# A change to a kernel

A Trainium2 kernel in raw Bass. Each change is traced through the code before it is run; then its result is given, and at the end why.

## The inputs

From the reference program:

~~~python
D_MODEL = 1024
BATCH = 1
SEQ = 512
DEPTH = 1
DEC_BATCH = 8
DEC_SEQ = 1
PAST_LEN = 4096
PAGE_SIZE = 128
D_A = D_MODEL
D_B = D_MODEL
GROUP = 128
CONV_A_W = 31
CONV_B_W = 3
CONV_F_W = 3
D_FF = 2816
D_IN = 2 * D_A + 3 * D_B + 2 * D_MODEL
RMS_EPS = 1e-6
LN_EPS = 1e-5
kernel_name = "hybrid_conformer_shortconv_convffn_step"
_drawn_inputs = setup_inputs
def setup_inputs(seed: int = 0) -> dict:
    key = jax.random.key(seed)
    ks = jax.random.split(key, 24)
    f32 = jnp.float32
    nrm = lambda k, shape, s: (jax.random.normal(k, shape, f32) * s)
    return {
        "x_prompt": nrm(ks[0], (BATCH, SEQ, D_MODEL), 1.0),
        "x_sample": nrm(ks[1], (DEC_BATCH, DEC_SEQ, D_MODEL), 1.0),
        "state_conv_a": nrm(ks[2], (DEPTH, DEC_BATCH, CONV_A_W - 1, D_A), 0.5),
        "state_conv_b": nrm(ks[3], (DEPTH, DEC_BATCH, CONV_B_W - 1, D_B), 0.5),
        "state_conv_ffn": nrm(ks[4], (DEPTH, DEC_BATCH, CONV_F_W - 1, D_FF), 1.0),
        "g_mix": 1.0 + nrm(ks[5], (DEPTH, D_MODEL), 0.02),
        "w_in": nrm(ks[6], (DEPTH, D_MODEL, D_IN), D_MODEL ** -0.5),
        "conv_a_w": nrm(ks[7], (DEPTH, CONV_A_W, D_A), CONV_A_W ** -0.5),
        "conv_a_b": nrm(ks[8], (DEPTH, D_A), 0.02),
        "ln_a_g": 1.0 + nrm(ks[9], (DEPTH, D_A), 0.02),
        "ln_a_b": nrm(ks[10], (DEPTH, D_A), 0.02),
        "w_a_out": nrm(ks[11], (DEPTH, D_A, D_MODEL), D_A ** -0.5),
        "conv_b_w": nrm(ks[12], (DEPTH, CONV_B_W, D_B), CONV_B_W ** -0.5),
        "w_b_out": nrm(ks[13], (DEPTH, D_B, D_MODEL), D_B ** -0.5),
        "w_o": nrm(ks[14], (DEPTH, D_MODEL, D_MODEL), D_MODEL ** -0.5),
        "g_ffn": 1.0 + nrm(ks[15], (DEPTH, D_MODEL), 0.02),
        "w_up": nrm(ks[16], (DEPTH, D_MODEL, 2 * D_FF), D_MODEL ** -0.5),
        "conv_f_w": nrm(ks[17], (DEPTH, CONV_F_W, D_FF), CONV_F_W ** -0.5),
        "w_down": nrm(ks[18], (DEPTH, D_FF, D_MODEL), D_FF ** -0.5),
        "g_final": 1.0 + nrm(ks[19], (D_MODEL,), 0.02),
    }
def setup_inputs(seed=0):
    import zlib
    import numpy as np
    out = dict(_drawn_inputs(seed))
    spreads = {}
    factors = {'conv_a_b': 4.754, 'ln_a_g': 7.707, 'ln_a_b': 8.0, 'g_ffn': 2.911, 'g_final': 2.836}
    for name, (base, spread) in spreads.items():
        noise = np.random.default_rng([zlib.crc32(name.encode()), seed]).standard_normal(out[name].shape)
        drawn = base * np.exp(spread * noise) if base else spread * noise
        out[name] = __import__('jax').numpy.asarray(drawn.astype(out[name].dtype))
    for name, factor in factors.items():
        out[name] = (out[name] * factor).astype(out[name].dtype)
    return out
~~~

## The kernel

This version passes the check below. Parts that the changes do not touch are left out, as marked.

~~~python
from contextlib import ExitStack
import concourse.bass as bass
from concourse import mybir
P = 128
ALU = mybir.AluOpType
ACT = mybir.ActivationFunctionType
F32 = mybir.dt.float32
F32R = mybir.dt.float32r
X = mybir.AxisListType.X
RMS_EPS = 1e-6
LN_EPS = 1e-5
RING = 4
POOL_TAPS = 10
DVE_TAPS = (15, 2, 4)
START = 1
def build(nc, x_prompt, x_sample, state_a, state_b, state_f, g_mix, w_in, conv_a_w, conv_a_b, ln_a_g, ln_a_b,
          w_a_out, conv_b_w, w_b_out, w_o, g_ffn, w_up, conv_f_w, w_down, g_final,
          y_prompt, y_sample, a_prompt, b_prompt, f_prompt, a_sample, b_sample, f_sample):
    _, SEQ, D = x_prompt.shape
    B = x_sample.shape[0]
    WA, WB = conv_a_w.shape[1], conv_b_w.shape[1]
    FF = w_down.shape[1]
    KT = D // P
    FT = FF // P
    N = SEQ + B
    H = N // 2
    PADA, PADB = WA - 1, WB - 1
    TT = SEQ // P
    POOL_N, DVE_N = POOL_TAPS, sum(DVE_TAPS)
    TAP_CUTS = [sum(DVE_TAPS[:j]) for j in range(len(DVE_TAPS) + 1)]
    MIX_N = DVE_TAPS[0]
    assert POOL_N + DVE_N == WA
    assert KT == 8 and FT == 22 and WB == 3 and N % 4 == 0 and H <= 512
    C_WA, C_BA, C_LG, C_LB, C_GM, C_GF, C_WB = 0, WA, WA + 1, WA + 2, WA + 3, WA + 4, WA + 5
    C_SB = C_WB + WB
    NC = C_SB + B * PADB
    CF_W = B * PADB
    NCF = CF_W + WB
    G_MIX, G_B, G_BOUT, G_GATE, G_AOUT, G_O, G_UP = 0, 32, 40, 48, 64, 72, 80
    G_DOWN = G_UP + 2 * FT
    KSPLIT = (6, 6, 5, 5)
    KFIRST = (0, 6, 12, 17)
    S_Q, S_V, S_M, S_H, S_G = 0, 8, 16, 24, 32
    SQUARE_STEPS = {2 + j: (2 * j, 2 * j + 1) for j in range(KT // 2)}
    ROOT_STEP = KT - 1
    with ExitStack() as ctx:
        def sb(name, shape, dt=F32, stack=ctx):
            return stack.enter_context(nc.sbuf_tensor(name, shape, dt))
        def sem(name):
            return ctx.enter_context(nc.semaphore(name))
        ident = sb("ident", [P, P])
        cst = sb("cst", [P, KT, NC])
        tmp = sb("tmp", [P, 3, N])
        cx = sb("cx", [P, PADB + N])
        stat = sb("stat", [P, 24])
        raw = sb("raw", [P, RING, KT, P])
        w_hi = sb("w_hi", [P, RING, KT, P], F32R)
        w_lo = sb("w_lo", [P, RING, KT, P], F32R)
        xT = sb("xT", [P, KT, N])
# ... lines 60 to 62 left out
        gate_a = sb("gate_a", [P, KT, N], F32, early)
        y_b = sb("y_b", [P, KT, N], F32, early)
        UW = PADA + N
# ... lines 66 to 68 left out
        FREE = KT * (3 * N + UW) - 2 * (FT - KT) * N
# ... lines 70 to 84 left out
        psum = ctx.enter_context(nc.psum_tensor("psum", [P, 8, 512], F32))
# ... lines 86 to 89 left out
        ybf = y_b[:, :, :].rearrange("p t n -> p (t n)")
        x_tok = [vf[:, t * D:(t + 1) * D] for t in range(TT)] + [ybf[0:B, D:2 * D]]
        TOK = [(TT, B)] + [(t, P) for t in range(TT)]
        Y_TOK = [(t, P) for t in range(TT - 1)] + [(TT, B)]
        crow = ybf[0:NC, 0:D]
        rms_inv = gate_a[:, 0, :]
        unit_row = gaf[:, N:N + P]
        diag = [gaf[:, N + (t + 1) * P:N + (t + 2) * P] for t in range(TT + 1)]
        u0 = KT * UW - FREE
# ... lines 99 to 109 left out
        h_tmp = [t0, t1, t2, cx[:, PADB:PADB + N]]
        win = t0[:, 0:B * WA].rearrange("p (b k) -> p b k", k=WA)
        win_w = t1[:, 0:B * WA].rearrange("p (b k) -> p b k", k=WA)
        SH = B * PADA // 2
# ... lines 114 to 118 left out
        ms, rs = stat[:, 0:5], stat[:, 5:10]
        win_sum = stat[:, 10:18]
        x_in = [sem(f"x_in{t}") for t in range(TT + 1)]
        rows_in, frows_in, gf_in, state_in = sem("rows_in"), sem("frows_in"), sem("gf_in"), [sem("state_in0"), sem("state_in1")]
        raw_in = [sem(f"raw_in{s}") for s in range(RING)]
        const_set, stat_set, ident_set = sem("const_set"), sem("stat_set"), sem("ident_set")
        cst_turned, cst_done = sem("cst_turned"), sem("cst_done")
        unit_set, x_squared, x_mean, x_root, x_inv, diag_done, rms_spread, rms_copied = (
            sem(n) for n in ("unit_set", "x_squared", "x_mean", "x_root", "x_inv", "diag_done", "rms_spread", "rms_copied"))
        x_turned, xT_done, hg_done, h_hi, h_lo_even, h_lo_odd = (
            sem(n) for n in ("x_turned", "xT_done", "hg_done", "h_hi", "h_lo_even", "h_lo_odd"))
        xT_half = sem("xT_half")
        hi_done, lo_done, mm_done, evicted = sem("hi_done"), sem("lo_done"), sem("mm_done"), sem("evicted")
# ... lines 132 to 149 left out
        def out_of(t):
            return t + 3
        def merged(i):
            return i + 3
        def summed(i, k):
            return (POOL_N - 1) * i + k + POOL_N
        def halves(ap):
            return ap.rearrange("p (a b) -> p a b", a=2)
        def tile(t, i, lo=0, hi=None):
            hi = t.shape[2] if hi is None else hi
            return t[:, bass.ds(i, 1), lo:hi].rearrange("p o n -> p (o n)")
        def scal(t, i, c):
            return t[:, bass.ds(i, 1), c:c + 1].rearrange("p o c -> p (o c)")
        def acc(s):
            return psum[:, 2 * (s % 2):2 * (s % 2) + 2, 0:H]
        stat_banks = psum[:, 6:8, 0:H]
        def kview(w, rows=None):
            w = w[0] if rows is None else w[0, rows[0]:rows[1], :]
            return w.rearrange("(k p) n -> p k n", p=P)
        wi = kview(w_in)
        COL = {"a_val": 0, "a_gate": D, "b_B": 2 * D, "b_C": 3 * D, "b_x": 4 * D, "g_A": 5 * D, "g_B": 6 * D}
        block = ctx.enter_context(nc.Block())
        @block.sync
        def _(sp):
            sp.dma_start(x_tok[TT], x_sample.rearrange("b s d -> (b s) d")).then_inc(x_in[TT], 16)
            for t in range(TT):
                if t == TT - 1:
                    for r, n, src in ((C_WA, WA, conv_a_w[0]), (C_BA, 1, conv_a_b), (C_LG, 1, ln_a_g), (C_LB, 1, ln_a_b),
                                      (C_GM, 1, g_mix), (C_GF, 1, g_ffn), (C_WB, WB, conv_b_w[0]),
                                      (C_SB, B * PADB, state_b[0].rearrange("b k c -> (b k) c"))):
                        sp.dma_start(crow[r:r + n, :], src).then_inc(rows_in, 16)
                sp.dma_start(x_tok[t], x_prompt[0, t * P:(t + 1) * P, :]).then_inc(x_in[t], 16)
            def load(g, s, src, k=KT):
                sp.wait_ge(lo_done, g - (RING - 1))
                sp.dma_start(raw[:, s, 0:k, :], src).then_inc(raw_in[s], 16)
            def pairs(first, names, w, it):
                for s in range(4):
                    c = names[s % 2] + (s // 2) * P + 2 * P * it
                    load(first + s, s, w[:, :, bass.ds(c, P)])
            for s in range(RING):
                c = (COL["a_val"], COL["a_gate"])[s % 2] + (s // 2) * P
                sp.dma_start(raw[:, s, :, :], wi[:, :, c:c + P]).then_inc(raw_in[s], 16)
            pairs(G_MIX + 4, (COL["b_C"], COL["b_x"]), wi, 0)
            with sp.Fori(1, KT // 2) as it:
                pairs(G_MIX + 8 * it, (COL["a_val"], COL["a_gate"]), wi, it)
                pairs(G_MIX + 8 * it + 4, (COL["b_C"], COL["b_x"]), wi, it)
            def plain(first, w, col):
                with sp.Fori(0, KT // RING) as it:
                    for s in range(RING):
                        load(first + RING * it + s, s, w[:, :, bass.ds(col + s * P + RING * P * it, P)])
            for old, new in ((state_a, a_sample), (state_b, b_sample), (state_f, f_sample)):
                k = old.shape[2]
                sp.dma_start(new[0, :, 0:k - 1, :], old[0, :, 1:k, :]).then_inc(old_out, 16)
            plain(G_B, wi, COL["b_B"])
            plain(G_BOUT, kview(w_b_out), 0)
            with sp.Fori(0, KT // 2) as it:
                pairs(G_GATE + 4 * it, (COL["g_A"], COL["g_B"]), wi, it)
            plain(G_AOUT, kview(w_a_out), 0)
            plain(G_O, kview(w_o), 0)
            wu = kview(w_up)
            with sp.Fori(0, FT // 2) as it:
                pairs(G_UP + 4 * it, (0, FF), wu, it)
            wd = kview(w_down)
            with sp.Fori(0, KT) as n:
                for s in range(RING):
                    load(G_DOWN + RING * n + s, s,
                         wd[:, KFIRST[s]:KFIRST[s] + KSPLIT[s], bass.ds(P * n, P)], KSPLIT[s])
            for j, (t, n) in enumerate(Y_TOK):
                sp.wait_ge(y_done, j + 1)
                out = y_prompt[0, t * P:(t + 1) * P, :] if t < TT else y_sample.rearrange("b s d -> (b s) d")
                sp.dma_start(out, y[0:n, t, :]).then_inc(y_out, 16)
            sp.wait_ge(y_out, 16 * (TT + 1))
            sp.wait_ge(old_out, 16 * 3)
            sp.wait_ge(state_out, 16 * 8)
        @block.gpsimd
        def _(pool):
            pool.sem_inc(pool_sum, summed(0, 0))
            pool.memset(ident[:, :], 0.0).then_inc(ident_set, 1)
            pool.wait_ge(ident_set, 1)
            pool.affine_select(out=ident[:, :], in_=ident[:, :], compare_op=ALU.not_equal, fill=1.0, base=0,
                               pattern=[[-1, P]], channel_multiplier=1).then_inc(ident_set, 1)
            pool.memset(u[:, :, 0:PADA], 0.0).then_inc(const_set, 1)
            pool.memset(cx[:, 0:PADB], 0.0).then_inc(const_set, 1)
            pool.wait_ge(const_set, 2)
            for k in range(1, KT, 2):
                pool.wait_ge(h_hi, k + 1)
                pool.tensor_tensor(act[:, 2 * k + 1, :], h_tmp[k % 4], act[:, 2 * k, :], ALU.subtract).then_inc(h_lo_odd, 1)
            for i in range(KT):
                part = gate_a[:, i, 0:SEQ]
                for k in range(1, POOL_N):
                    pool.wait_ge(prod_in, POOL_N * i + k + 1)
                    pool.wait_ge(pool_sum, summed(i, k - 1))
                    pool.tensor_tensor(part, part, prods[:, k - 1, :], ALU.add).then_inc(pool_sum, 1)
        @block.scalar
        def _(sc):
            for started in (tail_b_done, win_done, fg_tail, silu_done, y_squared):
                sc.sem_inc(started, START)
            def hi_split(g, s, k=KT, first=False):
                if first:
                    sc.wait_ge(raw_in[s], 16)
                else:
                    sc.wait_ge(raw_in[s], (g - s) * (16 // RING) + 16)
                    sc.wait_ge(mm_done, g - (RING - 1))
                sc.activation(w_hi[:, s, 0:k, :], raw[:, s, 0:k, :], ACT.Copy).then_inc(hi_done, 1)
            def evict(g, s, out, func):
                sc.wait_ge(mm_done, g + 1)
                sc.wait_ge(evicted, out_of(g - 1))
                sc.activation(halves(out), acc(s), func).then_inc(evicted, 1)
            def act_hi_split(out, src, sem_, value, scale=None):
                sc.wait_ge(sem_, value)
                if scale is None:
                    sc.activation(out, src, ACT.Copy).then_inc(act_hi, 1)
                else:
                    sc.activation(out, src, ACT.Copy, scale=scale).then_inc(act_hi, 1)
            sc.wait_ge(stat_set, 1)
            sc.activation(rs, ms, ACT.Sqrt).then_inc(table_set, 1)
            for j, (t, n) in enumerate(TOK):
                sc.wait_ge(x_in[t], 16)
                if j > 0:
                    sc.wait_ge(x_squared, j)
                sc.activation(tf[0:n, 0:D], x_tok[t], ACT.Square, accum_out=stat[0:n, 18 + t:19 + t]).then_inc(x_squared, 1)
                sc.wait_ge(x_mean, j + 1)
                sc.activation(rs[0:n, t:t + 1], ms[0:n, t:t + 1], ACT.Sqrt).then_inc(x_root, 1)
            sc.wait_ge(cst_turned, 1)
            sc.activation(cst[:, :, :], psum[:, 6, 0:KT * NC].rearrange("p (t c) -> p t c", c=NC), ACT.Copy).then_inc(cst_done, 1)
            sc.activation(rms_inv[:, SEQ:N], psum[:, 6, KT * NC:KT * NC + B], ACT.Copy).then_inc(rms_copied, 1)
            sc.wait_ge(x_turned, TT + 1)
            sc.activation(xT[:, 0:KT // 2, SEQ - P:SEQ], psum[:, 2 * (TT % 3), :].rearrange("p (k n) -> p k n", k=4),
                          ACT.Copy).then_inc(xT_half, 1)
            sc.wait_ge(rms_spread, TT + 1)
            sc.activation(rms_inv[:, 0:SEQ], psum[:, 7, 0:SEQ], ACT.Copy).then_inc(rms_copied, 1)
            hi_split(0, 0, first=True)
            for k in range(KT):
                if k == 2:
                    hi_split(1, 1, first=True)
                sc.wait_ge(hg_done, k + 1)
                sc.activation(act[:, 2 * k, :], h_tmp[k % 4], ACT.Copy).then_inc(h_hi, 1)
            for s in range(2, RING):
                hi_split(s, s, first=True)
            sc.activation(rs, ms, ACT.Sigmoid).then_inc(table_set, 1)
            def products(i, first, last):
                for k in range(first, last):
                    if k == 0:
                        sc.wait_ge(u_done, START + i + 1)
                        out = tile(gate_a, i, 0, SEQ)
                    else:
                        sc.wait_ge(pool_sum, summed(i - 1, k))
                        out = prods[:, k - 1, :]
                    sc.activation(out, tile(u, i, k, k + SEQ), ACT.Copy, scale=scal(cst, i, C_WA + k)).then_inc(prod_in, 1)
            prod_cuts = {2: ((0, 0, 4),), 3: ((0, 4, 8),), 4: ((0, 8, POOL_N), (1, 0, 1)), 5: ((1, 1, 4),), 6: ((1, 4, 8),),
                         7: ((1, 8, POOL_N),)}
            with sc.Fori(0, KT // 2) as it:
                for s in range(8):
# ... lines 303 to 313 left out
                    if s in (5, 7):
                        sc.wait_ge(evicted, out_of(g))
                        sc.activation(tail_b[:, :, bass.ds(i, 1)].rearrange("p r o -> p (r o)"), cx[:, SEQ:SEQ + PADB + B],
                                      ACT.Copy).then_inc(tail_b_done, 1)
            def load_state(i):
                src = state_a[0].rearrange("b k c -> (b k) c")[:, i * P:(i + 1) * P]
                sc.dma_start(st_row[i % 2], src.rearrange("(h p) c -> p h c", h=2)).then_inc(state_in[i % 2], 16)
# ... lines 321 to 325 left out
            def state_tile(i):
                sc.wait_ge(state_turned, i + 1)
                if i + 2 < KT:
                    load_state(i + 2)
                if i > 0:
                    sc.wait_ge(win_conv, START + 3 * i)
                sc.activation(win[:, :, 0:PADA], psum[:, 4, 0:B * PADA].rearrange("p (b k) -> p b k", k=PADA),
                              ACT.Copy).then_inc(win_done, 1)
                sc.activation(win[:, :, PADA:WA].rearrange("p b k -> p (b k)"), tile(u, i, PADA + SEQ, UW),
                              ACT.Copy).then_inc(win_done, 1)
            def b_step(i, s):
                state_tile(i)
                sc.wait_ge(pool_sum, summed(KT - 1, POOL_N - 1))
                act_hi_split(tile(mid, 2 * i), t2, evicted, out_of(G_B + i))
                hi_split(G_B + RING + i, s)
# ... lines 341 to 366 left out
            def gate_step(it, s):
                g = G_GATE + RING * it + s
                i = 2 * it + s // 2
                if s % 2 == 0:
                    evict(g, s, tile(gate_a, i), ACT.Sigmoid)
                else:
                    sc.wait_ge(yb_gated, START + i)
                    evict(g, s, t1, ACT.Sigmoid)
                hi_split(g + RING, s)
            def square(t):
                sc.wait_ge(centred, t + 1)
                if t > 0:
                    sc.wait_ge(ssum_done, START + t)
                sc.activation(t0, v[:, t, :], ACT.Square).then_inc(squared, 1)
            def swish(t):
                sc.wait_ge(v_norm, t + 1)
                sc.wait_ge(prod_done, START + t)
                sc.activation(t0, v[:, t, :], ACT.Sigmoid, scale=cst[:, t, C_LG:C_LG + 1],
                              bias=cst[:, t, C_LB:C_LB + 1]).then_inc(v_sig, 1)
                sc.activation(v[:, t, :], v[:, t, :], ACT.Identity, scale=cst[:, t, C_LG:C_LG + 1],
                              bias=cst[:, t, C_LB:C_LB + 1]).then_inc(v_affine, 1)
# ... lines 388 to 455 left out
            def y_square(n, par):
                for t in range(TT + 1):
                    rows = P if t < TT else B
                    src = psum[:, 4 + 2 * par, t * P:(t + 1) * P] if t < TT else psum[0:B, 5 + 2 * par, 0:P]
                    sc.activation(sq_junk[0:rows, t * P:(t + 1) * P], src, ACT.Square,
                                  accum_out=y_sq[0:rows, t, bass.ds(n, 1)]).then_inc(y_squared, 1)
            def down_split(n, s):
                hi_split(G_DOWN + RING * n + RING + s, s, KSPLIT[s])
# ... lines 464 to 482 left out
            sc.wait_ge(y_inv, 1)
            sc.activation(y[:, TT - 1, :], y[:, TT - 1, :], ACT.Copy, scale=rs[:, TT - 1:TT]).then_inc(y_done_sc, 1)
            sc.wait_ge(y_done_sc, 1)
            sc.dma_start(y_prompt[0, SEQ - P:SEQ, :], y[:, TT - 1, :]).then_inc(y_out, 16)
        @block.vector
        def _(ve):
# ... lines 489 to 493 left out
            def lo_split(g, s, k=KT, first=False):
                ve.wait_ge(hi_done, g + 1)
                if not first:
                    ve.wait_ge(mm_done, g - (RING - 1))
                ve.tensor_tensor(w_lo[:, s, 0:k, :], raw[:, s, 0:k, :], w_hi[:, s, 0:k, :], ALU.subtract).then_inc(lo_done, 1)
            def act_lo_split(out, src, hi, a):
                ve.wait_ge(act_hi, a + 1)
                ve.tensor_tensor(out, src, hi, ALU.subtract).then_inc(act_lo, 1)
            def out_of_psum(g, t):
                ve.wait_ge(mm_done, g + 1)
                ve.wait_ge(evicted, out_of(t - 1))
            def copy_xT(j):
                t, n = TOK[j]
                ve.wait_ge(x_turned, j + 1)
                pair = 2 * (j % 3)
                ve.tensor_scalar(xT[:, :, t * P:t * P + n].rearrange("p (b k) n -> p b k n", b=2),
                                 psum[:, pair:pair + 2, :].rearrange("p b (k n) -> p b k n", k=4)[:, :, :, 0:n],
                                 1.0, None, ALU.mult).then_inc(xT_done, 1)
            ve.memset(unit_row, 1.0).then_inc(unit_set, 1)
            ve.wait_ge(ident_set, 2)
            for j, (t, n) in enumerate(TOK):
                ve.wait_ge(x_squared, j + 1)
                ve.tensor_scalar(ms[0:n, t:t + 1], stat[0:n, 18 + t:19 + t], 1.0 / D, RMS_EPS, ALU.mult, ALU.add).then_inc(x_mean, 1)
                if 0 < j < TT:
                    copy_xT(j - 1)
                ve.wait_ge(x_root, j + 1)
                ve.reciprocal(rs[0:n, t:t + 1], rs[0:n, t:t + 1]).then_inc(x_inv, 1)
                ve.wait_ge(x_inv, j + 1)
                ve.tensor_scalar(diag[t][0:n, 0:n], ident[0:n, 0:n], rs[0:n, t:t + 1], None, ALU.mult).then_inc(diag_done, 1)
            copy_xT(TT - 1)
            ve.wait_ge(x_turned, TT + 1)
            ve.tensor_scalar(xT[:, KT // 2:KT, SEQ - P:SEQ], psum[:, 2 * (TT % 3) + 1, :].rearrange("p (k n) -> p k n", k=4),
                             1.0, None, ALU.mult).then_inc(xT_done, 1)
            ve.wait_ge(xT_done, TT + 1)
            ve.wait_ge(xT_half, 1)
            ve.wait_ge(cst_done, 1)
            ve.wait_ge(rms_copied, 2)
            ve.wait_ge(const_set, 2)
            for k in range(KT):
                if k >= 4:
                    ve.wait_ge((h_lo_even, h_lo_odd)[k % 2], k // 2 - 1)
                ve.scalar_tensor_tensor(out=h_tmp[k % 4], in0=xT[:, k, :], scalar=cst[:, k, C_GM:C_GM + 1], in1=rms_inv,
                                        op0=ALU.mult, op1=ALU.mult).then_inc(hg_done, 1)
                if k % 2 == 1:
                    ve.wait_ge(h_hi, k)
                    ve.tensor_tensor(act[:, 2 * k - 1, :], h_tmp[(k - 1) % 4], act[:, 2 * k - 2, :],
                                     ALU.subtract).then_inc(h_lo_even, 1)
            for s in range(RING):
                lo_split(s, s, first=True)
            def mix_taps(i, par, first, last):
                for k in range(first, last):
                    src, w = tile(u, i, POOL_N + k, POOL_N + k + SEQ), scal(cst, i, C_WA + POOL_N + k)
                    out = psum[:, 4 + 2 * par + k % 2, 0:SEQ]
                    if k == 0:
                        ve.wait_ge(u_done, START + i + 1)
                        ve.wait_ge(tap_merged, merged(i - 2))
                        ve.tensor_scalar(out, src, w, scal(cst, i, C_BA), ALU.mult, ALU.add).then_inc(dve_tap[0], 1)
                    elif k == 1:
                        ve.tensor_scalar(out, src, w, None, ALU.mult).then_inc(dve_tap[0], 1)
                    else:
                        ve.wait_ge(dve_tap[0], MIX_N * i + k - 1)
                        ve.scalar_tensor_tensor(out=tile(v, i, 0, SEQ) if k == MIX_N - 2 else out, in0=src, scalar=w,
                                                in1=out, op0=ALU.mult, op1=ALU.add).then_inc(dve_tap[0], 1)
                if last == MIX_N:
                    ve.wait_ge(dve_tap[0], MIX_N * i + MIX_N)
                    ve.tensor_tensor(tile(v, i, 0, SEQ), psum[:, 4 + 2 * par + (MIX_N - 1) % 2, 0:SEQ], tile(v, i, 0, SEQ),
                                     ALU.add).then_inc(tap_merged, 1)
            def taps(i, group, first, last):
                for j in range(first, last):
                    k = TAP_CUTS[group] + j
# ... lines 564 to 574 left out
            def narrow(i, out_main, out_side, w, w_c, state, s_c, done):
                for k in range(WB):
                    wk = scal(w, i, w_c + k)
                    side = cx[:, PADB + SEQ:PADB + N] if k == PADB else \
                        state[:, bass.ds(i, 1), s_c + k:s_c + B * PADB:PADB].rearrange("p o b -> p (o b)")
                    for j, (out, src) in enumerate(((out_main, cx[:, k:k + SEQ]), (out_side, side))):
                        if k == 0:
                            ve.tensor_scalar(out, src, wk, None, ALU.mult).then_inc(done, 1)
                        else:
                            ve.wait_ge(done, START + 6 * i + 2 * k + j - 1)
                            ve.scalar_tensor_tensor(out=out, in0=src, scalar=wk, in1=out, op0=ALU.mult,
                                                    op1=ALU.add).then_inc(done, 1)
# ... lines 587 to 651 left out
            def gate_step(it, s):
                g = G_GATE + RING * it + s
                if s % 2 == 1:
                    i = 2 * it + s // 2
                    ve.wait_ge(evicted, out_of(g))
                    ve.tensor_tensor(tile(y_b, i), tile(y_b, i), t1, ALU.mult).then_inc(yb_gated, 1)
                lo_split(g + RING, s)
            def square_sum(t, at):
                ve.wait_ge(squared, at + t + 1)
                ve.wait_ge(ssum_done, START + at + t)
                ve.tensor_tensor(ssum, ssum, t0, ALU.add).then_inc(ssum_done, 1)
            def root(n, eps):
                ve.wait_ge(var_done, n)
                ve.tensor_scalar(halves(rinv), stat_banks, eps, None, ALU.add).then_inc(var_eps, 1)
                ve.wait_ge(var_root, n)
                ve.reciprocal(rinv, rinv).then_inc(rinv_done, 1)
                ve.wait_ge(rinv_done, n)
# ... lines 669 to 743 left out
            def down_split(n, s):
                lo_split(G_DOWN + RING * n + RING + s, s, KSPLIT[s])
            def down_out(n, par):
                ve.wait_ge(mm_done, G_DOWN + RING * n + RING)
                ve.wait_ge(evicted, out_of(G_DOWN + n - 1))
                ve.wait_ge(y_turned, START + n)
                ve.tensor_tensor(halves((t0, t1)[par]), acc(par), halves(tile(xT, n)), ALU.add).then_inc(evicted, 1)
            def y_scale(n, par):
                ve.wait_ge(y_turned, START + n + 1)
                at = bass.ds(P * n, P)
                ve.tensor_tensor(y[:, 0:TT, at], psum[:, 4 + 2 * par, :].rearrange("p (t c) -> p t c", c=P),
                                 gf_row[:, at].rearrange("p (o c) -> p o c", o=1).broadcast_to([P, TT, P]),
                                 ALU.mult).then_inc(y_scaled, 1)
                ve.tensor_tensor(y[0:B, TT, at], psum[0:B, 5 + 2 * par, 0:P], gf_row[0:B, at], ALU.mult).then_inc(y_scaled, 1)
            ve.memset(y_sq, 1.0).then_inc(y_sq_set, 1)
            for s in range(RING - 1):
# ... lines 760 to 777 left out
            ve.wait_ge(y_sum, 1)
            ve.tensor_scalar(ms, stat[:, 18:18 + TT + 1], 1.0 / D, RMS_EPS, ALU.mult, ALU.add).then_inc(y_stat, 1)
            ve.wait_ge(y_root, 1)
            ve.reciprocal(rs, rs).then_inc(y_inv, 1)
            ve.wait_ge(y_inv, 1)
            ve.wait_ge(y_scaled, START + 2 * KT)
            for t, n in Y_TOK:
                ve.tensor_scalar(y[0:n, t, :], y[0:n, t, :], rs[0:n, t:t + 1], None, ALU.mult).then_inc(y_done, 1)
        @block.tensor
        def _(pe):
            pe.sem_inc(y_turned, START)
            def spread_rms(j):
                t, n = TOK[j]
                pe.wait_ge(diag_done, j + 1)
                out = psum[:, 7, t * P:(t + 1) * P] if t < TT else psum[:, 6, KT * NC:KT * NC + B]
                pe.matmul(out, unit_row[0:n, :], diag[t][0:n, 0:n], start=True, stop=True).then_inc(rms_spread, 1)
            pe.wait_ge(ident_set, 2)
            pe.wait_ge(unit_set, 1)
            for j, (t, n) in enumerate(TOK):
                pe.wait_ge(x_in[t], 16)
                if j >= 3:
                    pe.wait_ge(xT_done, j - 2)
                for k in range(KT):
                    last = pe.transpose(psum[:, 2 * (j % 3) + k // 4, (k % 4) * P:(k % 4) * P + n],
                                        x_tok[t][:, k * P:(k + 1) * P], ident[0:n, 0:n])
                last.then_inc(x_turned, 1)
                if j > 0:
                    spread_rms(j - 1)
                if j == TT - 1:
                    pe.wait_ge(rows_in, 16 * 8)
                    for k in range(KT):
                        last = pe.transpose(psum[:, 6, k * NC:(k + 1) * NC], crow[:, k * P:(k + 1) * P], ident[0:NC, 0:NC])
                    last.then_inc(cst_turned, 1)
            spread_rms(TT)
            def hi_pass(s, rhs, a, j, k, start):
                for part in range(2):
                    for h in range(2):
                        pe.matmul(a[:, h, :], w_hi[:, s, j, :], rhs[:, 2 * k + part, h * H:(h + 1) * H],
                                  start=start and part == 0, stop=False)
            def lo_pass(s, rhs, a, j, k, stop):
                for h in range(2):
                    last = pe.matmul(a[:, h, :], w_lo[:, s, j, :], rhs[:, 2 * k, h * H:(h + 1) * H], start=False, stop=stop)
                return last
            def unit(g, s, rhs, t=None, dst=None, ks=range(KT), first=True, final=True, done=None,
                     midway=None):
                t = g if t is None else t
                dst = s if dst is None else dst
                if first:
                    pe.wait_ge(evicted, out_of(t - 2))
                pe.wait_ge(hi_done, g + 1)
                a = psum[:, 2 * (dst % 2):2 * (dst % 2) + 2, 0:H]
                end = len(ks) - 1
                for j, k in enumerate(ks):
                    if j == end:
                        pe.wait_ge(lo_done, g + 1)
                        for jj in range(end):
                            lo_pass(s, rhs, a, jj, ks[jj], False)
# ... lines 835 to 839 left out
                lo_pass(s, rhs, a, end, ks[end], final).then_inc(mm_done, 1)
            def first_units():
                a = [psum[:, 2 * s:2 * s + 2, 0:H] for s in range(2)]
                pe.wait_ge(rms_copied, 2)
                pe.wait_ge(xT_done, TT + 1)
                for k in range(KT):
                    pe.wait_ge((h_lo_even, h_lo_odd)[k % 2], k // 2 + 1)
                    for s in range(2):
                        if k == 0:
                            pe.wait_ge(hi_done, s + 1)
                        hi_pass(s, act, a[s], k, k, k == 0)
                for s in range(2):
                    pe.wait_ge(lo_done, s + 1)
                    for k in range(KT):
                        last = lo_pass(s, act, a[s], k, k, k == KT - 1)
                    last.then_inc(mm_done, 1)
            def mean_over_features(src):
                for h in range(2):
                    last = pe.matmul(psum[:, 6 + h, 0:H], ones, src[:, h * H:(h + 1) * H], start=True, stop=True)
                return last
            def tiles_from(a):
                return lambda k: (act_lo, START + a + 1 + k)
# ... lines 862 to 867 left out
            def b_unit(i, s):
                unit(G_B + i, s, act)
                pe.wait_ge(state_in[i % 2], 16 * (i // 2) + 16)
                pe.wait_ge(win_done, START + 2 * i)
                for h in range(2):
                    last = pe.transpose(psum[:, 4, h * SH:(h + 1) * SH], st_row[i % 2][:, h, :], ident[0:SH, 0:SH])
                last.then_inc(state_turned, 1)
            for s in range(RING):
                b_unit(s, s)
            pe.wait_ge(a_packed, 2)
            pe.wait_ge(tail_b_done, START + KT)
            for j, src in enumerate((a_pack[:, 0:SH], a_pack[:, SH:2 * SH], a_pack[:, 2 * SH:],
                                     tail_b[:, :, :].rearrange("p r t -> p (r t)"))):
                pe.transpose(psum[0:src.shape[1], 5, j * P:(j + 1) * P], src, ident[:, :]).then_inc(a_turned, 1)
            for s in range(RING):
                b_unit(RING + s, s)
# ... lines 884 to 887 left out
            def mean():
                pe.wait_ge(vsum_done, START + KT)
                pe.wait_ge(sum_zero, 3)
                mean_over_features(vsum).then_inc(mean_done, 1)
            def variance():
                pe.wait_ge(ssum_done, START + KT)
                pe.wait_ge(centred, KT)
                mean_over_features(ssum).then_inc(var_done, 1)
# ... lines 896 to 910 left out
            def mean_square():
                pe.wait_ge(ssum_done, START + 2 * KT)
                mean_over_features(ssum).then_inc(var_done, 1)
# ... lines 914 to 926 left out
            def turn(n, par):
                pe.wait_ge(evicted, out_of(G_DOWN + n))
                src = (t0, t1)[par]
                for t in range(TT):
                    pe.transpose(psum[:, 4 + 2 * par, t * P:(t + 1) * P], src[:, t * P:(t + 1) * P], ident[:, :])
                pe.transpose(psum[0:B, 5 + 2 * par, 0:P], src[:, SEQ:N], ident[:, :]).then_inc(y_turned, 1)
            def down(n, par, turned=None):
                for s in range(RING):
                    unit(G_DOWN + RING * n + s, s, act, t=G_DOWN + n, dst=par,
                         ks=range(KFIRST[s], KFIRST[s] + KSPLIT[s]), first=s == 0, final=s == RING - 1,
                         done=tiles_from(S_G))
                    if s == 0 and turned is not None:
                        turn(turned, 1 - par)
# ... lines 940 to 952 left out
_INS = ['x_prompt', 'x_sample', 'state_conv_a', 'state_conv_b', 'state_conv_ffn', 'g_mix', 'w_in', 'conv_a_w',
        'conv_a_b', 'ln_a_g', 'ln_a_b', 'w_a_out', 'conv_b_w', 'w_b_out', 'w_o', 'g_ffn', 'w_up', 'conv_f_w',
        'w_down', 'g_final']
def kernel(**inputs):
# ... lines 957 to 962 left out
    for name in _INS:
        a = np.ascontiguousarray(inputs[name])
        arrays[f"in_{name}"] = a
        args.append(nc.dram_tensor(f"in_{name}", a.shape, mb.dt.from_np(a.dtype), kind="ExternalInput").ap())
    batch, seq, d = inputs["x_prompt"].shape
    depth, dec, pad_a, d_a = inputs["state_conv_a"].shape
    _, _, pad_b, d_b = inputs["state_conv_b"].shape
    _, _, pad_f, d_ff = inputs["state_conv_ffn"].shape
    outs = [(batch, seq, d), tuple(inputs["x_sample"].shape), (depth, batch, pad_a, d_a), (depth, batch, pad_b, d_b),
            (depth, batch, pad_f, d_ff), (depth, dec, pad_a, d_a), (depth, dec, pad_b, d_b), (depth, dec, pad_f, d_ff)]
    for i, shape in enumerate(outs):
        args.append(nc.dram_tensor(f"out_{i}", shape, mb.dt.float32, kind="ExternalOutput").ap())
# ... lines 975 to 978 left out
~~~

## The check

Each version is built for the chip and then run in the instruction-level simulator with its race detector on. The run must end, and the outputs must be finite and agree with the reference within bounds. A version can fail by a data race, a semaphore race, a deadlock, NaN or inf, wrong values, a read of memory that it has not written, or a refusal by the build. The simulator fills memory that was never written with NaN and refuses most reads of bytes that still belong to an earlier tile.

## Change 1, to the kernel above

~~~diff
--- before.py
+++ after.py
@@ -31,7 +31,7 @@
     MIX_N = DVE_TAPS[0]
     assert POOL_N + DVE_N == WA
     assert KT == 8 and FT == 22 and WB == 3 and N % 4 == 0 and H <= 512
-    C_WA, C_BA, C_LG, C_LB, C_GM, C_GF, C_WB = 0, WA, WA + 1, WA + 2, WA + 3, WA + 4, WA + 5
+    C_WA, C_BA, C_LG, C_LB, C_GF, C_WB = 0, WA, WA + 1, WA + 2, WA + 3, WA + 4
     C_SB = C_WB + WB
     NC = C_SB + B * PADB
     CF_W = B * PADB
@@ -49,6 +49,7 @@
         def sem(name):
             return ctx.enter_context(nc.semaphore(name))
         ident = sb("ident", [P, P])
+        gm = sb("gm", [P, KT])
         cst = sb("cst", [P, KT, NC])
         tmp = sb("tmp", [P, 3, N])
         cx = sb("cx", [P, PADB + N])
@@ -91,8 +92,10 @@
         x_tok = [vf[:, t * D:(t + 1) * D] for t in range(TT)] + [ybf[0:B, D:2 * D]]
         TOK = [(TT, B)] + [(t, P) for t in range(TT)]
         Y_TOK = [(t, P) for t in range(TT - 1)] + [(TT, B)]
-        crow = ybf[0:NC, 0:D]
-        rms_inv = gate_a[:, 0, :]
+        crow = [ybf[:, j * P:(j + 1) * P] for j in range(4)]
+        CROWS = [P, P, KT * (C_SB - C_LG), P]
+        assert KT * WA + KT == 2 * P and B * PADB * KT == P and KT * NC <= 512
+        gm_row = ybf[0:KT, 4 * P:5 * P]
         unit_row = gaf[:, N:N + P]
         diag = [gaf[:, N + (t + 1) * P:N + (t + 2) * P] for t in range(TT + 1)]
         u0 = KT * UW - FREE
@@ -119,12 +122,13 @@
         ms, rs = stat[:, 0:5], stat[:, 5:10]
         win_sum = stat[:, 10:18]
         x_in = [sem(f"x_in{t}") for t in range(TT + 1)]
+        gm_in, gm_turned, gm_set = sem("gm_in"), sem("gm_turned"), sem("gm_set")
         rows_in, frows_in, gf_in, state_in = sem("rows_in"), sem("frows_in"), sem("gf_in"), [sem("state_in0"), sem("state_in1")]
         raw_in = [sem(f"raw_in{s}") for s in range(RING)]
         const_set, stat_set, ident_set = sem("const_set"), sem("stat_set"), sem("ident_set")
         cst_turned, cst_done = sem("cst_turned"), sem("cst_done")
-        unit_set, x_squared, x_mean, x_root, x_inv, diag_done, rms_spread, rms_copied = (
-            sem(n) for n in ("unit_set", "x_squared", "x_mean", "x_root", "x_inv", "diag_done", "rms_spread", "rms_copied"))
+        unit_set, x_squared, x_mean, x_root, x_inv, diag_done, rms_spread = (
+            sem(n) for n in ("unit_set", "x_squared", "x_mean", "x_root", "x_inv", "diag_done", "rms_spread"))
         x_turned, xT_done, hg_done, h_hi, h_lo_even, h_lo_odd = (
             sem(n) for n in ("x_turned", "xT_done", "hg_done", "h_hi", "h_lo_even", "h_lo_odd"))
         xT_half = sem("xT_half")
@@ -163,6 +167,7 @@
         def acc(s):
             return psum[:, 2 * (s % 2):2 * (s % 2) + 2, 0:H]
         stat_banks = psum[:, 6:8, 0:H]
+        rms_inv = psum[:, 6:8, :].rearrange("p b n -> p (b n)")[:, 0:N]
         def kview(w, rows=None):
             w = w[0] if rows is None else w[0, rows[0]:rows[1], :]
             return w.rearrange("(k p) n -> p k n", p=P)
@@ -173,11 +178,6 @@
         def _(sp):
             sp.dma_start(x_tok[TT], x_sample.rearrange("b s d -> (b s) d")).then_inc(x_in[TT], 16)
             for t in range(TT):
-                if t == TT - 1:
-                    for r, n, src in ((C_WA, WA, conv_a_w[0]), (C_BA, 1, conv_a_b), (C_LG, 1, ln_a_g), (C_LB, 1, ln_a_b),
-                                      (C_GM, 1, g_mix), (C_GF, 1, g_ffn), (C_WB, WB, conv_b_w[0]),
-                                      (C_SB, B * PADB, state_b[0].rearrange("b k c -> (b k) c"))):
-                        sp.dma_start(crow[r:r + n, :], src).then_inc(rows_in, 16)
                 sp.dma_start(x_tok[t], x_prompt[0, t * P:(t + 1) * P, :]).then_inc(x_in[t], 16)
             def load(g, s, src, k=KT):
                 sp.wait_ge(lo_done, g - (RING - 1))
@@ -231,6 +231,8 @@
             pool.memset(u[:, :, 0:PADA], 0.0).then_inc(const_set, 1)
             pool.memset(cx[:, 0:PADB], 0.0).then_inc(const_set, 1)
             pool.wait_ge(const_set, 2)
+            pool.wait_ge(hi_done, 1)
+            pool.tensor_tensor(w_lo[:, 0, :, :], raw[:, 0, :, :], w_hi[:, 0, :, :], ALU.subtract).then_inc(lo_done, 1)
             for k in range(1, KT, 2):
                 pool.wait_ge(h_hi, k + 1)
                 pool.tensor_tensor(act[:, 2 * k + 1, :], h_tmp[k % 4], act[:, 2 * k, :], ALU.subtract).then_inc(h_lo_odd, 1)
@@ -261,6 +263,15 @@
                     sc.activation(out, src, ACT.Copy).then_inc(act_hi, 1)
                 else:
                     sc.activation(out, src, ACT.Copy, scale=scale).then_inc(act_hi, 1)
+            feature_rows = lambda ap: ap.rearrange("r (t c) -> (r t) c", c=P)
+            sc.dma_start(gm_row, feature_rows(g_mix)).then_inc(gm_in, 16)
+            taps_a = feature_rows(conv_a_w[0])
+            sc.dma_start(crow[0], taps_a[0:P, :]).then_inc(rows_in, 16)
+            sc.dma_start(crow[1][0:KT * WA - P, :], taps_a[P:KT * WA, :]).then_inc(rows_in, 16)
+            sc.dma_start(crow[1][KT * WA - P:P, :], feature_rows(conv_a_b)).then_inc(rows_in, 16)
+            for c, n, src in ((C_LG, 1, ln_a_g), (C_LB, 1, ln_a_b), (C_GF, 1, g_ffn), (C_WB, WB, conv_b_w[0])):
+                sc.dma_start(crow[2][KT * (c - C_LG):KT * (c - C_LG + n), :], feature_rows(src)).then_inc(rows_in, 16)
+            sc.dma_start(crow[3], feature_rows(state_b[0].rearrange("b k c -> (b k) c"))).then_inc(rows_in, 16)
             sc.wait_ge(stat_set, 1)
             sc.activation(rs, ms, ACT.Sqrt).then_inc(table_set, 1)
             for j, (t, n) in enumerate(TOK):
@@ -270,18 +281,16 @@
                 sc.activation(tf[0:n, 0:D], x_tok[t], ACT.Square, accum_out=stat[0:n, 18 + t:19 + t]).then_inc(x_squared, 1)
                 sc.wait_ge(x_mean, j + 1)
                 sc.activation(rs[0:n, t:t + 1], ms[0:n, t:t + 1], ACT.Sqrt).then_inc(x_root, 1)
-            sc.wait_ge(cst_turned, 1)
-            sc.activation(cst[:, :, :], psum[:, 6, 0:KT * NC].rearrange("p (t c) -> p t c", c=NC), ACT.Copy).then_inc(cst_done, 1)
-            sc.activation(rms_inv[:, SEQ:N], psum[:, 6, KT * NC:KT * NC + B], ACT.Copy).then_inc(rms_copied, 1)
             sc.wait_ge(x_turned, TT + 1)
             sc.activation(xT[:, 0:KT // 2, SEQ - P:SEQ], psum[:, 2 * (TT % 3), :].rearrange("p (k n) -> p k n", k=4),
                           ACT.Copy).then_inc(xT_half, 1)
-            sc.wait_ge(rms_spread, TT + 1)
-            sc.activation(rms_inv[:, 0:SEQ], psum[:, 7, 0:SEQ], ACT.Copy).then_inc(rms_copied, 1)
             hi_split(0, 0, first=True)
             for k in range(KT):
-                if k == 2:
+                if k == 1:
                     hi_split(1, 1, first=True)
+                if k == KT - 1:
+                    sc.wait_ge(cst_turned, 1)
+                    sc.activation(cst[:, :, :], psum[:, 5, 0:KT * NC].rearrange("p (c t) -> p t c", t=KT), ACT.Copy).then_inc(cst_done, 1)
                 sc.wait_ge(hg_done, k + 1)
                 sc.activation(act[:, 2 * k, :], h_tmp[k % 4], ACT.Copy).then_inc(h_hi, 1)
             for s in range(2, RING):
@@ -512,34 +521,40 @@
             ve.memset(unit_row, 1.0).then_inc(unit_set, 1)
             ve.wait_ge(ident_set, 2)
             for j, (t, n) in enumerate(TOK):
+                if j == TT:
+                    ve.wait_ge(gm_turned, 1)
+                    ve.tensor_scalar(gm[:, :], psum[:, 4, 0:KT], 1.0, None, ALU.mult).then_inc(gm_set, 1)
+                    copy_xT(TT - 1)
                 ve.wait_ge(x_squared, j + 1)
                 ve.tensor_scalar(ms[0:n, t:t + 1], stat[0:n, 18 + t:19 + t], 1.0 / D, RMS_EPS, ALU.mult, ALU.add).then_inc(x_mean, 1)
                 if 0 < j < TT:
                     copy_xT(j - 1)
+                if j == TT:
+                    ve.wait_ge(x_turned, TT + 1)
+                    ve.tensor_scalar(xT[:, KT // 2:KT, SEQ - P:SEQ], psum[:, 2 * (TT % 3) + 1, :].rearrange("p (k n) -> p k n", k=4),
+                                     1.0, None, ALU.mult).then_inc(xT_done, 1)
                 ve.wait_ge(x_root, j + 1)
                 ve.reciprocal(rs[0:n, t:t + 1], rs[0:n, t:t + 1]).then_inc(x_inv, 1)
                 ve.wait_ge(x_inv, j + 1)
                 ve.tensor_scalar(diag[t][0:n, 0:n], ident[0:n, 0:n], rs[0:n, t:t + 1], None, ALU.mult).then_inc(diag_done, 1)
-            copy_xT(TT - 1)
-            ve.wait_ge(x_turned, TT + 1)
-            ve.tensor_scalar(xT[:, KT // 2:KT, SEQ - P:SEQ], psum[:, 2 * (TT % 3) + 1, :].rearrange("p (k n) -> p k n", k=4),
-                             1.0, None, ALU.mult).then_inc(xT_done, 1)
             ve.wait_ge(xT_done, TT + 1)
             ve.wait_ge(xT_half, 1)
-            ve.wait_ge(cst_done, 1)
-            ve.wait_ge(rms_copied, 2)
+            ve.wait_ge(gm_set, 1)
+            ve.wait_ge(rms_spread, TT + 1)
             ve.wait_ge(const_set, 2)
             for k in range(KT):
                 if k >= 4:
                     ve.wait_ge((h_lo_even, h_lo_odd)[k % 2], k // 2 - 1)
-                ve.scalar_tensor_tensor(out=h_tmp[k % 4], in0=xT[:, k, :], scalar=cst[:, k, C_GM:C_GM + 1], in1=rms_inv,
+                ve.scalar_tensor_tensor(out=h_tmp[k % 4], in0=xT[:, k, :], scalar=gm[:, k:k + 1], in1=rms_inv,
                                         op0=ALU.mult, op1=ALU.mult).then_inc(hg_done, 1)
                 if k % 2 == 1:
                     ve.wait_ge(h_hi, k)
                     ve.tensor_tensor(act[:, 2 * k - 1, :], h_tmp[(k - 1) % 4], act[:, 2 * k - 2, :],
                                      ALU.subtract).then_inc(h_lo_even, 1)
-            for s in range(RING):
+            ve.wait_ge(lo_done, 1)
+            for s in range(1, RING):
                 lo_split(s, s, first=True)
+            ve.wait_ge(cst_done, 1)
             def mix_taps(i, par, first, last):
                 for k in range(first, last):
                     src, w = tile(u, i, POOL_N + k, POOL_N + k + SEQ), scal(cst, i, C_WA + POOL_N + k)
@@ -789,10 +804,13 @@
             def spread_rms(j):
                 t, n = TOK[j]
                 pe.wait_ge(diag_done, j + 1)
-                out = psum[:, 7, t * P:(t + 1) * P] if t < TT else psum[:, 6, KT * NC:KT * NC + B]
-                pe.matmul(out, unit_row[0:n, :], diag[t][0:n, 0:n], start=True, stop=True).then_inc(rms_spread, 1)
+                pe.matmul(rms_inv[:, t * P:t * P + n], unit_row[0:n, :], diag[t][0:n, 0:n], start=True, stop=True).then_inc(rms_spread, 1)
             pe.wait_ge(ident_set, 2)
             pe.wait_ge(unit_set, 1)
+            def warm(n, bank):
+                for _ in range(n):
+                    pe.transpose(psum[:, bank, 2 * P:3 * P], ident[:, :], ident[:, :])
+            warm(8, 7)
             for j, (t, n) in enumerate(TOK):
                 pe.wait_ge(x_in[t], 16)
                 if j >= 3:
@@ -801,14 +819,16 @@
                     last = pe.transpose(psum[:, 2 * (j % 3) + k // 4, (k % 4) * P:(k % 4) * P + n],
                                         x_tok[t][:, k * P:(k + 1) * P], ident[0:n, 0:n])
                 last.then_inc(x_turned, 1)
+                warm(1, 7)
                 if j > 0:
                     spread_rms(j - 1)
                 if j == TT - 1:
-                    pe.wait_ge(rows_in, 16 * 8)
-                    for k in range(KT):
-                        last = pe.transpose(psum[:, 6, k * NC:(k + 1) * NC], crow[:, k * P:(k + 1) * P], ident[0:NC, 0:NC])
-                    last.then_inc(cst_turned, 1)
+                    pe.wait_ge(gm_in, 16)
+                    pe.wait_ge(xT_done, j)
+                    pe.transpose(psum[:, 4, 0:KT], gm_row, ident[0:KT, 0:KT]).then_inc(gm_turned, 1)
+            warm(6, 5)
             spread_rms(TT)
+            warm(6, 5)
             def hi_pass(s, rhs, a, j, k, start):
                 for part in range(2):
                     for h in range(2):
@@ -840,7 +860,7 @@
                 lo_pass(s, rhs, a, end, ks[end], final).then_inc(mm_done, 1)
             def first_units():
                 a = [psum[:, 2 * s:2 * s + 2, 0:H] for s in range(2)]
-                pe.wait_ge(rms_copied, 2)
+                pe.wait_ge(xT_half, 1)
                 pe.wait_ge(xT_done, TT + 1)
                 for k in range(KT):
                     pe.wait_ge((h_lo_even, h_lo_odd)[k % 2], k // 2 + 1)
@@ -848,6 +868,11 @@
                         if k == 0:
                             pe.wait_ge(hi_done, s + 1)
                         hi_pass(s, act, a[s], k, k, k == 0)
+                    if k == KT // 2 - 1:
+                        pe.wait_ge(rows_in, 16 * 8)
+                        for j, n in enumerate(CROWS):
+                            last = pe.transpose(psum[:, 5, sum(CROWS[:j]):sum(CROWS[:j]) + n], crow[j][0:n, :], ident[0:n, 0:n])
+                        last.then_inc(cst_turned, 1)
                 for s in range(2):
                     pe.wait_ge(lo_done, s + 1)
                     for k in range(KT):
~~~

### Trace

1. Diff, in order.
   - `C_GM` goes. Constants become C_WA 0, C_BA 31, C_LG 32, C_LB 33, C_GF 34, C_WB 35, C_SB 38, NC 54.
   - New SBUF tensor `gm` [128, 8], 32 bytes per partition.
   - `crow` becomes four [128, 128] blocks of `ybf`, and `gm_row` is added. `rms_inv` leaves `gate_a`.
   - Semaphores `gm_in`, `gm_turned`, `gm_set` are added; `rms_copied` is removed.
   - `rms_inv` is now banks 6 and 7, the first 520 columns.
   - Constant-row DMAs move from sync to scalar.
   - Pool makes `w_lo` slot 0 and increments `lo_done`.
   - Scalar drops both `rms_inv` copies, splits weight 1 at k == 1, and copies `cst` from bank 5 at k == 7.
   - Vector adds the `gm` copy, moves the last xT copies, reads `rms_inv` from PSUM, and starts `lo_split` at slot 1.
   - PE adds `warm`, the `gm_row` transpose, and constant transposes inside `first_units`.

2. Row layout. KT*WA = 248, so `crow[0]` holds rows 0..127 and `crow[1]` holds 120 tap rows plus 8 rows of `conv_a_b`. Row 248 = 31*8 is C_BA. `crow[2]` has 8*(38-32) = 48 rows: LG at 0, LB at 8, GF at 16, WB at 24..47. `crow[3]` has 16*8 = 128 rows. The offsets in bank 5 are 0, 128, 256, 304, and 304 = 8*38 = 8*C_SB. Total 432 = KT*NC, below 512. The read `"p (c t) -> p t c", t=KT` takes column c*8+t, which matches `(r t) c` rows. DMAs on `rows_in`: 1+1+1+4+1 = 8, so 128 is the full count.

3. SBUF overlap. `crow` covers ybf columns 0..511, `gm_row` 512..639 on 8 partitions, and `x_tok[TT]` 1024..2047. They are disjoint. Could y_b be written before the later crow reads finish? Vector's step on y_b comes after `ve.wait_ge(cst_done, 1)`, which follows `cst_turned`. Scalar passes k == 7 only after `cst_turned`. Pool's printed code writes no y_b.

4. `rms_inv` in PSUM. For t = 0..3 the matmul writes columns 128t..128t+127 of bank 6; for t = 4 it writes 512..519, bank 7 columns 0..7. No output crosses a bank. Each has start=True; the Trainium skill's PSUM page says this clears bits, not data, and nothing accumulates there. The vector op has in0 in SBUF, scalar in SBUF and in1 in PSUM, one PSUM tensor input, which is legal; the advanced-details page allows one instruction to read several banks.

5. Does `warm` spoil or collide? `warm(8, 7)` and `warm(1, 7)` write bank 7 columns 256..383, away from 0..7. Vector reads bank 7 only after `ve.wait_ge(rms_spread, TT + 1)`, and all bank-7 warms precede `spread_rms(TT)` on PE, whose matmuls complete in order. The last `warm(6, 5)` is bank 5 while vector reads 6 and 7.

6. Bank trips. Pairs: j=0 banks 0,1; j=1 banks 2,3; j=2 banks 4,5; j=3 banks 0,1; j=4 banks 2,3. At j == 3 PE waits `xT_done` 3. Increments come from copy_xT(0) at vector trip 1, (1) at trip 2, (2) at trip 3, so banks 4,5 have been read before the `gm_row` transpose into bank 4 and before either `warm(6, 5)`. At j=4 PE waits xT_done 2, freeing banks 2,3. Vector then reads bank 4 after `gm_turned`, banks 0,1 in copy_xT(3), and bank 3 after `x_turned` 5, while scalar reads bank 2. PE meanwhile writes 2,3 only before `x_turned` 5, then 7, 6, 5. No shared bank.

7. Is there a cycle at trip 4? Vector waits `gm_turned`, which needs `gm_in`, `diag_done` 3 (vector trip 2) and `xT_done` 3 (vector trip 3). Trip 3 needs x_squared 4 and x_root 4 from scalar, which need x_mean 3 and 4, each issued earlier. Then `x_turned` 5 is posted before PE reaches `spread_rms(3)`, so it does not depend on diag 4 of the current vector trip. x_mean 5 is issued before the `x_turned` wait. No cycle.

8. `first_units` writes banks 0..3. The removed `rms_copied` wait covered scalar's bank-2 read; `pe.wait_ge(xT_half, 1)` now covers it, and xT_done 5 (four copy_xT plus the last half) covers the vector reads.

9. Scalar at k == 7 waits `cst_turned`, posted by PE after k = 3. PE needs h_lo_even 2 and h_lo_odd 2, hence h_hi up to 4, and hi_done 2 from k == 1. Scalar has issued h_hi 1..7 by then. Vector's hg trips 4..7 need h_lo_even 1,2 and h_lo_odd 1,2, all obtainable. Pool waits hi_done 1, posted before the scalar loop. The loop closes without deadlock. PE writes bank 5 mid-group; the open groups sit in banks 0..3, so their bits are untouched.

10. `lo_done` now has two incrementers. Does any wait see a mixed count? Pool gives 1; vector executes `ve.wait_ge(lo_done, 1)` before its slot 1 write, giving 2, 3, 4. PE's wait for 1 and sync's load of g=4 (`lo_done` 1) therefore mean pool's op specifically. That load overwrites raw slot 0 after pool read it, and scalar's read finished before hi_done 1. Pool operands are all SBUF, dtypes as in vector's version, so no PSUM rule is touched. The next `w_lo` slot 0 write waits `mm_done`.

11. `gm`: vector writes it from bank 4 and waits `gm_set` 1 before use as scalar, a cure that the VectorE page names. gm[:, k] holds g_mix[128k+p], the right order. h_tmp 0 and 1 overlay the Square junk; vector has waited x_squared 5.

12. `cst` read by scalar in `products`: same engine as its writer. `u_done` is awaited first for k == 0; its vector increment follows `cst_done`, assuming it lies in the mix steps, whose body is partly left out. Vector's own taps follow `cst_done` directly, which also frees bank 5 for `mix_taps` at par 0. Banks 6,7 are rewritten only after mix units that depend on every hg product.

13. Diag and unit_row in gate_a columns 520 on: PE's last read ends at rms_spread 5, before hg_done 1, so later scalar writes of gate_a follow it.

14. The space growth is 32 bytes net, and the full total cannot be formed from the printed lines. Bodies of `mix_steps`, `taps`, `b_step`, `unit` and `kernel` are partly left out and give nothing against the change.

15. Weighing: no fault found. The riskiest new access is the bank 5 constant transpose with scalar's read and vector's later writes of that bank, closed by `pe.wait_ge(xT_done, j)`, `cst_turned` and `ve.wait_ge(cst_done, 1)`. Next is pool's share of `lo_done`, closed by `ve.wait_ge(lo_done, 1)`. The forecast is a pass.

Verdict before the run: it passes the check (chance of passing: 89 in 100).

### Result

The version passed the check. It also gave the right result on a Trainium2 chip.

## Why change 1 passed

A near version failed with a data race:

~~~text
PsumBankConflict: PSUM bank conflict (core 0): DVE READ(psum) and the earlier PE WRITE(psum) both use PSUM bank 7, partitions 0-31, and nothing orders them: the earlier instruction is PE instruction #71 and engine DVE is only synchronized with PE instructions through #65.
Prior Instruction I-4911 :  PE Matmult out=[dt.float32@psum_set+3840:[[4096, 128], [1, 128]]] in=[dt.float32@ident_set:[[128, 128], [1, 128]], dt.float32@ident_set:[[128, 128], [1, 128]]] start_tensor_calc=True stop_tensor_calc=True is_transpose=True tile_size=(128, 128) tile_position=(0, 0) 
[cut]
~~~

From that version to this one:

~~~diff
--- before.py
+++ after.py
@@ -808,8 +808,8 @@
             pe.wait_ge(ident_set, 2)
             pe.wait_ge(unit_set, 1)
-            def warm(n):
+            def warm(n, bank):
                 for _ in range(n):
-                    pe.transpose(psum[:, 7, 2 * P:3 * P], ident[:, :], ident[:, :])
-            warm(8)
+                    pe.transpose(psum[:, bank, 2 * P:3 * P], ident[:, :], ident[:, :])
+            warm(8, 7)
             for j, (t, n) in enumerate(TOK):
                 pe.wait_ge(x_in[t], 16)
@@ -820,5 +820,5 @@
                                         x_tok[t][:, k * P:(k + 1) * P], ident[0:n, 0:n])
                 last.then_inc(x_turned, 1)
-                warm(1)
+                warm(1, 7)
                 if j > 0:
                     spread_rms(j - 1)
@@ -827,7 +827,7 @@
                     pe.wait_ge(xT_done, j)
                     pe.transpose(psum[:, 4, 0:KT], gm_row, ident[0:KT, 0:KT]).then_inc(gm_turned, 1)
-            warm(6)
+            warm(6, 5)
             spread_rms(TT)
-            warm(6)
+            warm(6, 5)
             def hi_pass(s, rhs, a, j, k, start):
                 for part in range(2):
~~~

The easiest place to break is `rms_inv`, which now stays in PSUM. VectorE reads banks 6 and 7 for all eight products after `ve.wait_ge(rms_spread, TT + 1)`. That wait orders VectorE behind PE only through `spread_rms(TT)`, so anything PE issues afterwards must avoid those banks until PE has passed a wait that covers VectorE's eight reads. The last `warm(6, 5)` writes bank 5.

In the near version it was `warm(6)` with `psum[:, 7, 2 * P:3 * P]`. The message shows an output offset of 3840 = 7*512 + 256, and a VectorE read synchronized through PE #65 against PE #71. Those are six transposes apart, matching the `warm(6)` after `spread_rms(TT)`. Disjoint columns do not help. The PSUM page and the message both go by bank and 32-partition quadrant.

Bank 5 is free at that point. `copy_xT(2)` was its last VectorE reader, and PE passed `pe.wait_ge(xT_done, j)` with j = 3 before the `gm_row` transpose. Bank 5 next holds the constants: PE writes them in order after the warms, ScalarE reads them after `cst_turned`, and VectorE passes `cst_done` before its taps. The bank 7 warms that remain all precede the `rms_spread` increment VectorE waits for.

The trace in hindsight. The forecast was right. Step 5 decided it, with step 6 clearing bank 5.

Step 7 is false where it says "diag 4 of the current vector trip". Trip j = 4 posts `diag_done` 5. `diag_done` 4 came from trip j = 3, so `spread_rms(3)` could not have blocked that trip either. The conclusion of no cycle stands.

Step 14 is false where it says "32 bytes net". `gm` adds KT * 4 = 32 bytes per partition, but `NC` falls from 55 to 54, so `cst` loses KT * 4 = 32 bytes, and the net growth of these tensors is zero.

Step 11's overlay of `h_tmp` on the Square junk, step 12's placing of `u_done` and of later writers of banks 6 and 7, and step 3's first writer of `y_b` rest on left-out lines. The pass shows only that the checker found no fault there; it does not prove those statements.

To carry over. When a result stays in PSUM for another engine to read, list every PE write issued after the matmul whose semaphore the reader waits on, dummy warm-up transposes included, and compare banks and quadrants rather than columns. If such a write is moved to another bank, check that bank's last reader too.
